# A change to a kernel

A Trainium2 kernel in raw Bass. Each change is traced through the code before it is run; then its result is given, and at the end why.

## The inputs

From the reference program:

~~~python
D_MODEL = 1024
BATCH = 1
SEQ = 256
DEPTH = 2
CHUNK = 64
GDN_HEADS = 8
GDN_DK = 128
GDN_DV = 128
GDN_CONV = 4
GDN_QK = GDN_HEADS * GDN_DK
GDN_V = GDN_HEADS * GDN_DV
GDN_IN = 2 * GDN_QK + 2 * GDN_V + 2 * GDN_HEADS
GDN_DT_MIN = 1e-3
GDN_DT_MAX = 1e-1
S5_GROUP = 16
S5_GROUPS = D_MODEL // S5_GROUP
S5_STATE = 64
S5_DT_MIN = 1e-3
S5_DT_MAX = 1e-1
D_FF = 11 * D_MODEL // 4
N_EXPERTS = 8
TOP_K = 2
D_FF_EXPERT = D_FF // 2
N_EVEN = (DEPTH + 1) // 2
N_ODD = DEPTH // 2
ALPHA = (2 * DEPTH) ** 0.25
BETA_INIT = (8 * DEPTH) ** -0.25
LN_EPS = 1e-5
NORM_EPS = 1e-6
DEPTH_2 = 1
MIX_WIDTH = D_MODEL
POOL_WIDTH = MIX_WIDTH // 2
POOL_WINDOWS = (2, 4, 8, 16)
N_POOL_GROUPS = len(POOL_WINDOWS)
POOL_GROUP = POOL_WIDTH // N_POOL_GROUPS
NA_WIDTH = MIX_WIDTH - POOL_WIDTH
NA_HEAD_DIM = 64
NA_HEADS = NA_WIDTH // NA_HEAD_DIM
GRID_W = 64
WIN_ROWS = 8
WIN_COLS = 16
COL_BLOCK = 16
COL_BAND = 2 * WIN_COLS
N_COL_BLOCKS = GRID_W // COL_BLOCK
D_FF_2 = 4 * D_MODEL
EPS = 1e-6
def setup_inputs(seed=0):
    out = dict(first_inputs(seed))
    for name, value in second_inputs(seed + 1).items():
        if name != "x":
            out[name + "_2"] = value
    return out
def setup_inputs(seed=0):
    import zlib
    import numpy as np
    out = dict(_drawn_inputs(seed))
    spreads = {}
    factors = {'gdn_norm_g': 8.0,
     's5_lam_re': 64.0,
     's5_lam_im': 21.404,
     's5_log_dt': 23.218,
     's5_b_re': 34.46,
     's5_b_im': 4.076,
     's5_c_re': 46.272,
     's5_c_im': 38.592,
     'moe_b_router': 8.0,
     'norm_mix_g_2': 4.599,
     'norm_mlp_g_2': 3.384,
     'final_g_2': 8.265}
    for name, (base, spread) in spreads.items():
        noise = np.random.default_rng([zlib.crc32(name.encode()), seed]).standard_normal(out[name].shape)
        drawn = base * np.exp(spread * noise) if base else spread * noise
        out[name] = jnp.asarray(drawn.astype(out[name].dtype))
    for name, factor in factors.items():
        out[name] = (out[name] * factor).astype(out[name].dtype)
    return out
~~~

## The kernel

This version passes the check below. Parts that the changes do not touch are left out, as marked.

~~~python
from contextlib import ExitStack
import numpy as np
import concourse.bass as bass
from concourse import mybir
P = 128
F32 = mybir.dt.float32
ALU = mybir.AluOpType
ACT = mybir.ActivationFunctionType
AX = mybir.AxisListType.X
SEQ, DM = 256, 1024
NT = SEQ // P
KT = DM // P
# ... lines 13 to 15 left out
FE = 1408
# ... lines 17 to 25 left out
EC = 4
EW1, EW2 = FE // EC, DM // EC
EK = KT // EC
ESLAB = EK * FE
SLOTS, ST = 96, 3
MAX_PASS = -(-SEQ // SLOTS)
ER = EW1 - 2 * P
EXPERTS = 8
# ... lines 34 to 46 left out
C_ID, C_TRI, C_LOW, C_ONE, C_REV, C_LV = 0, 1, 2, 3, 4, 5
LEVELS = 7
C_M0 = C_LV
C_EYE = C_LV + LEVELS
C_IOTA = C_EYE + 1
N_CONST = C_IOTA + 1
def shape_constants():
# ... lines 54 to 66 left out
    const = np.concatenate([np.asarray(m, np.float32) for m in mats], axis=1)
# ... lines 68 to 77 left out
    return const, pool, mask
def build(nc, A, out):
    with ExitStack() as ctx:
        def sb(name, shape):
            return ctx.enter_context(nc.sbuf_tensor(name, shape, F32))
        def sem(name):
            return ctx.enter_context(nc.semaphore(name))
        xres = sb("xres", [P, NT, DM])
        xT = sb("xT", [P, KT, SEQ])
        const = sb("const", [P, N_CONST, P])
        norm_w = sb("norm_w", [P, 2, DM])
        small = sb("small", [P, 896])
        arena = sb("arena", [P, 44288])
        banks = [ctx.enter_context(nc.psum_tensor(f"bank{i}", [P, 512], F32)) for i in range(8)]
        def region(off, *dims, parts=P):
            n = int(np.prod(dims))
            ap = arena[0:parts, off:off + n]
            if len(dims) == 1:
                return ap
            names = "abcde"[:len(dims)]
            return ap.rearrange(f"p ({' '.join(names)}) -> p {' '.join(names)}",
                                **{n: d for n, d in zip(names[1:], dims[1:])})
# ... lines 100 to 110 left out
        def mat(i):
            return const[:, i, :]
        def over(ap, n):
            return ap[:, None, :].broadcast_to((ap.shape[0], n, ap.shape[1]))
        def four(bank):
            return bank[:, :].rearrange("p (a b) -> p a b", a=4)
        ident = mat(C_ID)
        stats, mv, rstd, shift = vec(NT, 2, 6), vec(NT, 2), vec(NT), vec(NT)
        eps_ln, eps_rms, one_c, zero_c = vec(1), vec(1), vec(1), vec(1)
# ... lines 120 to 124 left out
        root, q_scale, v_scale, k_scale = vec(NT, 16), vec(NT, 8), vec(NT, 8), vec(NT, 8)
        router_b, logits, top, gate = vec(8), vec(NT, 8), vec(NT, 8), vec(NT, 8)
        rank, etop = vec(NT, 8), vec(NT, 2)
        w8, rho8 = vec(2, PAIRS), vec(PAIRS)
# ... lines 129 to 134 stand in the diff
        token_rows = ctx.enter_context(nc.sbuf_tensor("token_rows", [P, 2 * NT], mybir.dt.int32))
        nmax, psum_p = vec(2, 2), vec(2, 2)
        d_small = vec(PAIRS)
        vrows = xT[0:101, 0, 0:128]
# ... lines 139 to 149 left out
        out_w = [region(o_, 2, DM) for o_ in (6144, 22600, 16384, 20480)]
# ... lines 151 to 155 left out
        f1 = [region(6144 * i, KT, FC * P) for i in range(FF_SETS)]
        f3 = [region(6144 * i + 2048, KT, FC * P) for i in range(FF_SETS)]
        f2 = [region(6144 * i + 4096, FC, DM) for i in range(FF_SETS)]
        hT = region(18432, 2, FC, SEQ)
        hsil = region(19456, 2, SEQ)
        m_up_at = [17920, 23552, 29184, 0]
# ... lines 162 to 177 stand in the diff
        KD = region(39424, PIECE, P, parts=2 * GC)
        skip = region(40448, 4, GC, parts=2 * GC)
        Bb = region(40576, 2, PAIRS, GC)
        Ct = region(41600, 2, PAIRS, GC)
# ... lines 182 to 186 left out
        lam_raw = region(31232, 2, STATE, parts=32)
        lam_raw2 = region(31360, 2, STATE, parts=32)
# ... lines 189 to 201 left out
        s5_in_w = [region(o_, 4, DM) for o_ in (0, 6144)]
        u_r = region(37376, PAIRS // 2, SUB, GC)
        y_sb = region(0, 2, SUB, 4 * GC)
        hidT = region(2048, KT, SEQ)
# ... lines 206 to 214 left out
        glu = [region(o_, KT, 512) for o_ in (29184, 33280, 8192, 12288)]
        gsig = region(37376, NT, DM)
# ... lines 217 to 224 left out
        in2 = [region(o_, KT, 512) for o_ in (20480, 24576, 28672, 16384)]
        out2 = [region(4096 * c, 4, DM) for c in range(2)]
# ... lines 227 to 230 left out
        mix_g = region(14848 + GRID, DM)
# ... lines 232 to 236 left out
        slots = nc.dram_tensor("slot_rows", (MAX_PASS * EXPERTS + 1, SLOTS, DM), F32, kind="Internal").ap()
        k_dram = nc.dram_tensor("k_scratch", (2 * GC, PAIRS, 2 * P), F32, kind="Internal").ap()
        x_loaded, const_loaded, vecs_loaded = sem("x_loaded"), sem("const_loaded"), sem("vecs_loaded")
        normw_loaded, small_loaded = sem("normw_loaded"), sem("small_loaded")
# ... lines 241 to 272 left out
        glu_done, sig_done, glu_read = sem("glu_done"), sem("sig_done"), sem("glu_read")
        route_done, route_read, route_a = sem("route_done"), sem("route_read"), sem("route_a")
        chosen_ready, place_done, passes_ready = sem("chosen_ready"), sem("place_done"), sem("passes_ready")
        m_loaded = [sem(f"expert_slabs{i}_loaded") for i in range(2 * EC)]
        routed, gath_done, xg_ready = sem("routed"), sem("gather_done"), sem("xg_ready")
        rows_moved, xrow_loaded, x_mixed = sem("rows_moved"), sem("expert_rows_loaded"), sem("x_mixed")
        y_stored, y_fetched = sem("y_stored"), [sem(f"y_fetched{n}") for n in range(NT)]
        m_up, m_sil, m_h, m_hT = sem("expert_up"), sem("expert_silu"), sem("expert_h"), sem("expert_hT_ready")
        m_slab, m_y = sem("expert_slab_used"), sem("expert_y")
        m_yread_a, m_yread_v = sem("expert_y_by_scalar"), sem("expert_y_by_vector")
# ... lines 283 to 335 left out
        def s5_pool(pool, link):
# ... lines 337 to 341 left out
            for gh in range(2):
                half = slice(64 * gh, 64 * gh + 64)
                pool.dma_start(dts[half], bass.AP(A["s5_log_dt"].tensor, 32 * gh, [[0, 64], [1, 32]])).then_inc(s5_loaded, 16)
# ... lines 345 to 374 left out
        def _(sp):
            ident_in = A["shape_const"].rearrange("p (a b) -> p a b", b=P)
            sp.dma_start(const[:, 0:1], ident_in[:, 0:1]).then_inc(x_loaded, 16)
            sp.dma_start(xres[:], A["x"][0].rearrange("(n p) d -> p n d", p=P)).then_inc(x_loaded, 16)
            w_in = A["gdn_w_in"][0].rearrange("(k p) f -> p k f", p=P)
            for b in range(8):
# ... lines 381 to 383 left out
                if b == 0:
                    sp.dma_start(const[:, 1:N_CONST], ident_in[:, 1:N_CONST]).then_inc(const_loaded, 16)
# ... lines 386 to 420 left out
            sp.wait_ge(xrow_loaded, 16)
# ... lines 422 to 429 left out
            for i, c in enumerate((0, 2, 1, 3)):
# ... lines 431 to 433 left out
            def expert_loads(e, k, first=False):
                w1e, w3e = (A[f"moe_w{i}"][0][bass.ds(e, 1)].rearrange("e (p k) f -> p (e k) f", p=P) for i in (1, 3))
                w2e = A["moe_w2"][0][bass.ds(e, 1)].rearrange("e (p x) d -> p (e x) d", p=P)
                for s in range(EC):
                    if not first:
                        if s < EC - 1:
                            sp.wait_ge(m_slab, k * 3 + s - 2)
                        else:
                            sp.wait_ge(m_up, k * 6)
                    elif s >= EC - 2:
                        sp.wait_ge(glu_done, 2 * s + 2)
                    sp.dma_start(m1[s], w1e[:, EK * s:EK * s + EK]).then_inc(m_loaded[s], 16)
                    sp.dma_start(m3[s], w3e[:, EK * s:EK * s + EK]).then_inc(m_loaded[s], 16)
                for q in range(EC):
                    if not first:
                        sp.wait_ge(m_y, k * (EC + 2) + q - 5) if q < EC - 1 else sp.wait_ge(m_y, k * (EC + 2))
# ... lines 450 to 465 stand in the diff
            sp.wait_ge(p_done, 12)
            w_up = A["w_up_2"][0].rearrange("(k p) f -> p k f", p=P)
            for i in range(4):
# ... lines 469 to 482 left out
        def _(pool):
            count = [0]
            def link(ins):
                count[0] += 1
                ins.then_inc(chain_p, 1)
                pool.wait_ge(chain_p, count[0])
# ... lines 489 to 492 left out
            pool.dma_start(region(38984, KT, 16), A["gdn_w_in"][0].rearrange("(k p) f -> p k f", p=P)[:, :, 4096:4112]).then_inc(ba_w_loaded, 16)
# ... lines 494 to 496 left out
            def norm_load(slot, name, off):
                pool.dma_start(norm_w[:, slot, :], every(A[name], DM, off)).then_inc(normw_loaded, 16)
# ... lines 499 to 503 left out
            for j in range(4):
                pool.wait_ge(dec_a, 2 * (j + 1))
                s = slice(4 * j, 4 * j + 4)
                nc.gpsimd.tensor_tensor(decL[:, s, :], decL[:, s, :], over(mat(C_LOW), 4), ALU.mult).then_inc(dec_ready, 1)
                nc.gpsimd.tensor_tensor(decT[:, s, :], decT[:, s, :], over(mat(C_TRI), 4), ALU.mult).then_inc(dec_ready, 1)
# ... lines 509 to 512 left out
            norm_load(0, "ln_g", DM)
            norm_load(1, "ln_b", DM)
            for n in (2, 3):
                pool.wait_ge(norm_done, 4 * n)
                norm_load(0, "ln_g", n * DM)
                norm_load(1, "ln_b", n * DM)
            slot_rows = slots.rearrange("a s d -> (a s) d")
            pool.wait_ge(xrow_loaded, 16)
            pool.wait_ge(routed, 2)
# ... lines 522 to 544 stand in the diff
                    src = bass.AP(A["rpb_2"].tensor, (7 + i - r) * 31 - 48, [[1, GRID], [15 * 31, AH], [1, GRID]])
                    dst = bias[GRID * (r % 2):GRID * (r % 2) + GRID, r // 2, :, GRID * i:GRID * i + GRID]
                    pool.dma_start(dst, src).then_inc(b2_loaded, 16)
            pool.dma_start(amask, A["shape_mask"]).then_inc(b2_loaded, 16)
# ... lines 549 to 554 left out
            for n in range(NT):
                v = bias[:, n].rearrange("p h (i k) -> p (h i) k", k=GRID)
                ins = nc.gpsimd.tensor_tensor(v, v, over(amask, AH * 4), ALU.add)
                ins.then_inc(bias_ready, 1)
        @block.vector
        def _(dve):
            V_ = nc.vector
            count = [0]
            def link(ins):
                count[0] += 1
                ins.then_inc(chain_v, 1)
                dve.wait_ge(chain_v, count[0])
            for c, val in ((eps_ln, LN_EPS), (eps_rms, EPS), (one_c, 1.0), (zero_c, 0.0)):
# ... lines 568 to 570 left out
            def take_x(n, at=None):
                j = 3 * n
                bank = at[j % 2] if at else banks[4 + j]
                dve.wait_ge(xt_tr, 4 * seen_xt[0] + j + 1)
                V_.tensor_copy(xT[:, 4 * (j % 2):4 * (j % 2) + 4, P * n:P * n + P], four(bank)).then_inc(xt_v, 1)
# ... lines 576 to 585 left out
            V_.tensor_tensor(tmp_a, ba[:, :, 8:16], over(dt_b, NT), ALU.add).then_inc(ba_v, 1)
# ... lines 587 to 589 left out
            link(V_.tensor_tensor(tmp_a, tmp_a, tmp_b, ALU.add))
# ... lines 591 to 619 left out
            def key_products(j):
# ... lines 621 to 629 left out
                V_.tensor_tensor(D[:, s], D[:, s], over(ident, 4), ALU.add).then_inc(kq_read, 1)
# ... lines 631 to 654 left out
            for lv in range(1, LEVELS):
                for j in range(4):
# ... lines 657 to 659 left out
                    V_.tensor_tensor(QT[:, s], four(banks[j % 2]), over(mat(C_LV + lv), 4), ALU.mult).then_inc(lv_qe, 1)
# ... lines 661 to 715 left out
            def affine(signal, n):
# ... lines 717 to 724 left out
                for hf in range(2):
                    V_.scalar_tensor_tensor(halves[hf], halves[hf], rstd[:, n:n + 1], b_[hf], ALU.mult, ALU.add).then_inc(norm_done, 1)
# ... lines 727 to 815 left out
            def s5_skip_blocks(j, i):
# ... lines 817 to 823 left out
                V_.tensor_tensor(kd_piece[:, :, 0:GC], kd_piece[:, :, 0:GC], skip, ALU.add).then_inc(kd_ready, 1)
# ... lines 825 to 860 left out
            for n in (1, 2, 4, 8, 16):
# ... lines 862 to 869 left out
                link(V_.tensor_tensor(new_im, t1, t0, ALU.add))
# ... lines 871 to 876 left out
            for j in range(NPIECE):
# ... lines 878 to 885 left out
                V_.tensor_tensor(turned[:, 0], turned[:, 0], cross[:, 1], ALU.add)
                link(V_.tensor_tensor(turned[:, 1], turned[:, 1], cross[:, 0], ALU.subtract))
                link(V_.tensor_tensor_scan(flat(scanned), decay8[:, j].rearrange("p r a n -> p (r a n)"), flat(turned), 0.0, ALU.mult, ALU.add))
# ... lines 889 to 892 left out
                link(V_.tensor_tensor(E[:, 1, pr, 1:NSUB], turned[:, 1, :, 0:NSUB - 1], cross[:, 0, :, 0:NSUB - 1], ALU.add))
                V_.memset(scratch1, 0.0).then_inc(h_ready, 1)
            gated = [0]
            def gated_products(n, hf):
                dve.wait_ge(sig_done, 2 * n + hf + 1)
                v = gsig[:, n, 512 * hf:512 * hf + 512]
                V_.tensor_tensor(v, banks[2 * hf + n][:, :], v, ALU.mult).then_inc(glu_read, 1)
                gated[0] += 1
                dve.wait_ge(glu_read, gated[0])
# ... lines 902 to 904 left out
            link(V_.tensor_tensor(logits, banks[0][:, 0:16].rearrange("p (n e) -> p n e", n=NT), over(router_b, NT), ALU.add))
            mine = logits[:, :, :, None].broadcast_to((P, NT, 8, 8))
            other = logits[:, :, None, :].broadcast_to((P, NT, 8, 8))
            tri = mat(C_EYE)[:, 32:96].rearrange("p (a b) -> p a b", a=8)[:, None].broadcast_to((P, NT, 8, 8))
            V_.tensor_tensor(cmp_b, other, mine, ALU.is_gt)
            link(V_.tensor_tensor(cmp_a, other, mine, ALU.is_equal))
            link(V_.tensor_tensor(cmp_a, cmp_a, tri, ALU.mult))
            link(V_.tensor_tensor(cmp_a, cmp_a, cmp_b, ALU.add))
            link(V_.tensor_reduce(rank, cmp_a, AX, ALU.add))
            V_.tensor_scalar(chosen, rank, 2.0, None, ALU.is_lt).then_inc(chosen_ready, 1)
# ... lines 915 to 920 left out
            dve.wait_ge(chosen_ready, 1)
            link(V_.tensor_tensor(place, banks[1][:, 0:16].rearrange("p (n e) -> p n e", n=NT), chosen, ALU.mult))
            for n in range(NT):
# ... lines 924 to 936 stand in the diff
            link(V_.tensor_tensor(row_of, row_of, place, ALU.add))
            link(V_.tensor_scalar(place, place, 2.0 * SLOTS, turns_on, ALU.is_gt, ALU.mult))
            link(V_.tensor_tensor(row_of, row_of, place, ALU.add))
            link(V_.tensor_scalar(rank[:, 0], mat(C_IOTA)[:, 0:8], float(SLOTS), None, ALU.mult))
            link(V_.tensor_tensor(row_of, row_of, over(rank[:, 0], NT), ALU.add))
            link(V_.tensor_tensor(row_of, row_of, chosen, ALU.mult))
            V_.tensor_reduce(rows_f[:, 0], row_of, AX, ALU.max)
            link(V_.tensor_reduce(rows_f[:, 1], row_of, AX, ALU.add))
            link(V_.tensor_tensor(rows_f[:, 1], rows_f[:, 1], rows_f[:, 0], ALU.subtract))
            link(V_.tensor_tensor(rank, row_of, rows_f[:, 0][:, :, None].broadcast_to((P, NT, 8)), ALU.is_equal))
            link(V_.tensor_scalar(rows_f, rows_f, -1.0, None, ALU.add))
            V_.tensor_copy(token_rows[:, :], rows_f.rearrange("p a b -> p (a b)")).then_inc(routed, 1)
            dve.wait_ge(route_a, 1)
            link(V_.tensor_scalar(etop[:, :, 1:2], etop[:, :, 1:2], 1.0, None, ALU.add))
            link(V_.reciprocal(etop[:, :, 1:2], etop[:, :, 1:2]))
            link(V_.tensor_tensor(gate, gate, etop[:, :, 1:2].broadcast_to((P, NT, 8)), ALU.mult))
            link(V_.tensor_tensor(gate, gate, chosen, ALU.mult))
            link(V_.tensor_tensor(row_of, gate, rank, ALU.mult))
# ... lines 955 to 978 stand in the diff
                dve.wait_ge(loaded, count)
                V_.scalar_tensor_tensor(dst[:, n], xres[:, n], rstd[:, n:n + 1], weight, ALU.mult, ALU.mult).then_inc(norm_done, 2)
            def add_products(n, done, count):
                for hf in range(2):
                    dve.wait_ge(done, count(hf))
                    v = xres[:, n, 512 * hf:512 * hf + 512]
                    last = V_.tensor_tensor(v, banks[2 * n + hf][:, :], v, ALU.add)
# ... lines 986 to 1054 left out
        def _(act):
            A_ = nc.scalar.activation
            count = [0]
            def link(ins):
                count[0] += 1
                ins.then_inc(chain_a, 1)
                act.wait_ge(chain_a, count[0])
            seen_xt = [0]
            def take_x(n, at=None):
                j = n + 1
                bank = at[j % 2] if at else banks[4 + j]
                act.wait_ge(xt_tr, 4 * seen_xt[0] + j + 1)
                nc.scalar.copy(xT[:, 4 * (j % 2):4 * (j % 2) + 4, P * n:P * n + P], four(bank)).then_inc(xt_a, 1)
# ... lines 1068 to 1071 left out
            def gates():
# ... lines 1073 to 1076 left out
                A_(tmp_b, tmp_b, ACT.Ln, bias=one_c).then_inc(ba_a, 1)
# ... lines 1078 to 1097 left out
            for b in range(6):
                for m in range(4 * b, 4 * b + 4):
# ... lines 1100 to 1103 left out
                    nc.scalar.copy(pre[:, m, CONV - 1:], src).then_inc(pre_ready, 1)
# ... lines 1105 to 1120 left out
            for i in range(4 * (LEVELS - 2)):
                j = i % 4
                act.wait_ge(d_tr, 5 + i)
                nc.scalar.copy(D[:, 4 * j:4 * j + 4], four(banks[4 + j % 2])).then_inc(d_evac, 1)
# ... lines 1125 to 1158 left out
            def take_w(j, ri):
                if j == 0:
                    act.wait_ge(kz_stored, 64)
                    act.wait_ge(xrow_loaded, 16)
                    act.wait_ge(bb_ready, 1)
                for h4 in range(2):
                    act.wait_ge(w_tr, 4 * j + 2 * ri + h4 + 1)
                    nc.scalar.copy(W1T[:, ri, PIECE * j + 4 * h4:PIECE * j + 4 * h4 + 4], four(banks[6 + h4])).then_inc(w_in, 1)
            for m in range(FC * FF_CHUNKS):
# ... lines 1168 to 1173 left out
                if m == S5_FIRST - 2:
                    act.wait_ge(kz_stored, 64)
                    act.dma_start(slots.rearrange("a s d -> s a d"),
                                  kzero[0:SLOTS, None, :].broadcast_to((SLOTS, MAX_PASS * EXPERTS + 1, DM))).then_inc(xrow_loaded, 16)
# ... lines 1178 to 1195 left out
            for i in (1, 3):
                act.wait_ge(u_done, i + 1)
                nc.scalar.copy(u_r[:, :, 2 * i:2 * i + 2], by_group(banks[i])).then_inc(ur_a, 1)
            for j in (1, 3):
                act.wait_ge(u_tr, j + 1)
                nc.scalar.copy(U[:, 4 * j:4 * j + 4].rearrange("p a b c -> p (a b c)"), banks[4 + j][:, :]).then_inc(u_a, 1)
            for j in range(NPIECE):
                for ri in range(2):
                    act.wait_ge(e_done, 2 * j + ri + 1)
                    src = banks[(2 * j + ri) % 4][:, :].rearrange("p (a b c) -> p a b c", a=8, b=2)
                    for gh in range(2):
                        half = slice(64 * gh, 64 * gh + 64)
                        last = nc.scalar.copy(E[half, ri, 8 * j:8 * j + 8], src[half, :, gh])
                    last.then_inc(e_read, 1)
            def take_y(j):
# ... lines 1211 to 1213 left out
                nc.scalar.copy(y_sb[:, j % 2].rearrange("p s (d c) -> p d s c", c=GC),
# ... lines 1215 to 1230 left out
                    A_(gsig[:, n, 512 * hf:512 * hf + 512], banks[4 + 2 * hf + n][:, :], ACT.Sigmoid, bias=zero_c).then_inc(sig_done, 1)
                layer_norm(n)
                take_x(n, (banks[4], banks[6]))
            act.wait_ge(route_read, 1)
# ... lines 1235 to 1248 stand in the diff
                    nc.scalar.copy(ysb[:, t], bank[:, 0:EW2]).then_inc(m_yread_a, 1)
                act.wait_ge(m_yread_a, k * 2 + 4)
                act.wait_ge(m_yread_v, k + 2)
# ... lines 1252 to 1259 stand in the diff
            for n in range(NT):
                layer_norm(n)
                act.wait_ge(norm_done, 14 + 4 * n)
                mean_square(n)
# ... lines 1264 to 1289 left out
        def _(pe):
            mm = nc.tensor.matmul
            def transpose(dst, src):
                k = src.shape[0]
# ... lines 1294 to 1299 stand in the diff
                    if normed is not None:
                        pe.wait_ge(norm_done, 2 * normed + j + 1)
                    bank = at[j % 2] if at else banks[4 + j]
                    for i in range(4):
                        c = 4 * (j % 2) + i
                        last = transpose(four(bank)[:, i], src[:, n, P * c:P * c + P])
# ... lines 1306 to 1310 left out
            def t_form(bank, w, m, x=xT, at=0):
                for k in range(KT):
                    last = mm(bank[:, at:at + SEQ], w[:, k, P * m:P * m + P], x[:, k, :], start=(k == 0), stop=(k == KT - 1))
                return last
            def half_form(bank, w, m, n, at=0):
                for k in range(KT):
                    last = mm(bank[:, at + P * n:at + P * n + P], w[:, k, P * m:P * m + P], xT[:, k, P * n:P * n + P], start=(k == 0), stop=(k == KT - 1))
                return last
            def token_major(bank, x, w, n, k0=0, total=KT):
                nk = w.shape[1]
                for k in range(nk):
                    last = mm(bank, x[:, k0 + k, P * n:P * n + P], w[:, k], start=(k0 + k == 0), stop=(k0 + k == total - 1))
# ... lines 1323 to 1329 left out
            def gate_product():
                w_ba = region(38984, KT, 16)
# ... lines 1332 to 1335 left out
            def cumulated_g():
                pe.wait_ge(g_ready, 1)
                pe.wait_ge(vec_ok, 1)
                mm(banks[3][:, 0:16], mat(C_TRI), g.rearrange("p a b -> p (a b)"), start=True, stop=True).then_inc(grow_done, 1)
                for j in range(4):
                    for b in range(4 * j, 4 * j + 4):
                        gcol = g.rearrange("p a b -> p (a b)")[:, b:b + 1]
                        last = mm(four(banks[4 + j])[:, b % 4], gcol.broadcast_to((P, P)), mat(C_TRI), start=True, stop=True)
                    last.then_inc(grow_done, 1)
            def square_sums(i):
# ... lines 1346 to 1348 left out
                for hh in range(2):
                    for n in range(NT):
                        at = 8 * (16 * n + 2 * i + hh)
                        last = mm(banks[5][:, at:at + 8], sq[:, i, SEQ * hh + P * n:SEQ * hh + P * n + P], mat(C_ONE)[:, 0:8], start=True, stop=True)
                last.then_inc(ss_ready, 1)
            def in_product(m):
# ... lines 1355 to 1357 left out
                if m < 16:
                    bank = banks[m % 3]
                    if m >= 3:
                        pe.wait_ge(pre_ready, m - 2)
                elif m < 24:
                    bank = banks[6 + m % 2]
                    pe.wait_ge(dec_a, 10) if m < 18 else pe.wait_ge(pre_ready, m - 1)
                else:
                    bank = z_bank[m]
                t_form(bank, region(4096 * (b % 4), KT, 512), m % 4).then_inc(in_tile, 1)
# ... lines 1368 to 1468 left out
            def each(j, bank, pairs, sem_=rec):
# ... lines 1470 to 1603 left out
            for c in range(1, FF_CHUNKS):
                arrived(pe, ("ffn_w3", c))
                for m in range(FC * c, FC * c + FC):
# ... lines 1607 to 1610 left out
                    t_form(banks[4 + m % 2], f3[c % FF_SETS], m % FC, at=SEQ).then_inc(up_done, 1)
# ... lines 1612 to 1650 left out
            def y_piece(j):
# ... lines 1652 to 1655 left out
                for d in range(4):
                    dst = four(banks[4 + j % 2])[:, d]
                    for ri in range(2):
                        for a2 in range(2):
                            pr = PIECE * j + 4 * a2 + d
                            for gh in range(2):
                                half = slice(64 * gh, 64 * gh + 64)
                                mm(dst[64 * a2 + 32 * gh:64 * a2 + 32 * gh + 32], E[half, ri, pr], V[half, ri, pr, 1:SUB + 1].rearrange("p k c -> p (k c)"),
                                   start=(ri == 0), stop=False, skip_group_check=True)
                    for a2 in range(2):
                        pr = PIECE * j + 4 * a2 + d
                        for gh in range(2):
                            last = mm(dst[64 * a2 + 32 * gh:64 * a2 + 32 * gh + 32], U[:, pr % 16, 2 * gh + pr // 16], T[j][:, gh, 4 * a2 + d],
# ... lines 1669 to 1687 left out
            def glu_product(n, hf, c):
                arrived(pe, ("glu", 2 * hf + c))
                for i, k in enumerate((0, 4, 1, 5, 2, 6, 3, 7)):
                    if hf == n == c == 0 and k == 3:
                        pe.wait_ge(hid_ready, 16)
                    last = mm(banks[4 * c + 2 * hf + n][:, :], hidT[:, k, P * n:P * n + P], glu[2 * hf + c][:, k], start=(i == 0), stop=(i == KT - 1))
                last.then_inc(glu_done, 1)
            for counter, n in ((m_yread_a, 2), (m_yread_v, 1), (y_stored, 64)):
                pe.sem_inc(counter, n)
            for n, hf in ((0, 0), (0, 1), (1, 0)):
                glu_product(n, hf, 0)
                glu_product(n, hf, 1)
            turn_x(xres, 0, 4, (banks[4], banks[6]))
            glu_product(1, 1, 0)
            need_x()
# ... lines 1703 to 1708 stand in the diff
            pe.wait_ge(chosen_ready, 1)
            mm(banks[1][:, 0:8], mat(C_TRI), chosen[:, 0], start=True, stop=True)
            mm(banks[1][:, 8:16], mat(C_TRI), chosen[:, 1], start=True, stop=False)
            mm(banks[1][:, 8:16], mat(C_ONE), chosen[:, 0], start=False, stop=True)
            mm(banks[1][:, 16:24], mat(C_ONE), chosen[:, 0], start=True, stop=False)
            mm(banks[1][:, 16:24], mat(C_ONE), chosen[:, 1], start=False, stop=True).then_inc(place_done, 1)
            pe.wait_ge(routed, 1)
            for i in range(2):
                for c in range(4):
                    for n in range(NT):
                        last = mm(banks[6 + i][:, SLOTS * c:SLOTS * c + SLOTS], xres[:, n, 4 * i + c:DM:KT], pick[:, n],
# ... lines 1720 to 1761 stand in the diff
            token_major(banks[0][:, :], xT, in2[0], 0).then_inc(p_done, 1)
            arrived(pe, ("in2", 1))
            for m in range(2):
                half_form(banks[4 + m], in2[1], m, 0)
# ... lines 1766 to 1783 left out
            for gi in range(4):
                if gi >= 2:
                    pe.wait_ge(pool_read, gi - 1)
                for n in range(NT):
                    last = mm(banks[6 + gi % 2][:, 0:SEQ], u2[:, n, P * gi:P * gi + P], poolw[:, n, gi], start=(n == 0), stop=(n == 1))
                last.then_inc(pool_done, 1)
            for gi in range(4):
# ... lines 1791 to 1793 left out
                mm(banks[6 + gi % 2][:, 0:SEQ], wpool[:, gi], poolT[:, gi], start=True, stop=True).then_inc(mix_done, 1)
# ... lines 1795 to 1797 left out
            def scores(hp):
                for n in range(NT):
# ... lines 1800 to 1802 left out
                    for e in range(2):
                        pp = slice(64 * e, 64 * e + 64)
                        mm(banks[2 * n + e][:, 0:SEQ], q2[pp, hp, P * n:P * n + P], k2[pp, hp, :], start=True, stop=False)
                    for e in range(2):
                        last = mm(banks[2 * n + e][:, 0:SEQ], mat(C_REV), bias[:, n, 2 * hp + e], start=False, stop=True)
# ... lines 1808 to 1891 left out
~~~

## The check

Each version is built for the chip and then run in the instruction-level simulator with its race detector on. The run must end, and the outputs must be finite and agree with the reference within bounds. A version can fail by a data race, a semaphore race, a deadlock, NaN or inf, wrong values, a read of memory that it has not written, or a refusal by the build. The simulator fills memory that was never written with NaN and refuses most reads of bytes that still belong to an earlier tile. The race detector takes semaphore waits and drains, with what follows from them, as order. Queue order serves between TensorE's matmuls and transposes, except in the row-tile case below; on another engine it does not order a compute instruction's write after an earlier compute instruction's read, whatever the distance. It also counts as data races, when nothing orders them, two engines on one PSUM bank and 32-partition quadrant, reads included; two matmuls from different row tiles of one tiling mode into one bank and quadrant; and two Pool instructions in which different Q7 cores both read or both write the same 16 partitions, the cores being counted from each operand's start partition. A wait on an engine's compute instruction covers its earlier compute instructions. Most reads of SBUF or PSUM bytes last written under another tensor's name are refused, padding included.

## Change 1, to the kernel above

~~~diff
--- before.py
+++ after.py
@@ -129,6 +129,7 @@
         w_router = vec(KT, 8)
         chosen = vec(NT, 8)
         place, row_of = vec(NT, 8), vec(NT, 8)
+        row_in, gate_else = row_of[:, 0, 0:NT], row_of[:, 1, 0:NT]
         rows_f, gate_of, pool_pad = vec(2, NT), vec(2, NT), vec(1)
         passes_f, scratch1 = vec(1), vec(1)
         passes = ctx.enter_context(nc.sbuf_tensor("passes", [P, 1], mybir.dt.int32))
@@ -162,16 +163,17 @@
         m1 = [region(o_, EK, FE) for o_ in m_up_at]
         m3 = [region(o_ + ESLAB, EK, FE) for o_ in m_up_at]
         m2 = [region(5632 + 3 * DM * q, 3, DM) for q in range(EC)]
-        xg = region(34816, KT, SLOTS)
+        xg = region(34816, ST, KT, 32)
         msil = region(35584, ST, EW1)
         y_first = region(36640, NT, DM)
         mh = region(38688, ST, EW1)
         mhT = region(39840, ST, EW1)
-        xrow = region(40992, DM, parts=SLOTS)
+        xrow = region(40992, ST, EW2)
+        y_turn = region(40960, DM, parts=SLOTS)
+        back = region(43008, SEQ, parts=SLOTS)
         pick = region(42016, NT, SLOTS)
         ysb = region(42208, ST, EW2)
         cmp_a, cmp_b = region(43008, NT, 8, 8), region(43136, NT, 8, 8)
-        y_last = region(32768, NT, DM)
         V = region(19968, 2, PAIRS, 9, GC)
         W1T = region(29184, 2, PAIRS, P)
         Wp = region(37376, 2, PIECE, SUB, GC)
@@ -450,16 +452,14 @@
                     sp.dma_start(m2[q][:, 0:min(3, FE_T - 3 * q)], w2e[:, 3 * q:min(3 * q + 3, FE_T)]).then_inc(m_loaded[EC + q], 16)
             expert_loads(0, 0, first=True)
             sp.wait_ge(passes_ready, 1)
-            n_pass = sp.value_load(passes[0:1, 0:1], min_val=1, max_val=MAX_PASS)
-            with sp.Fori(1, n_pass * EXPERTS) as k:
+            n_more = sp.value_load(passes[0:1, 0:1], min_val=0, max_val=MAX_PASS - 1)
+            with sp.Fori(1, n_more * EXPERTS + EXPERTS) as k:
                 expert_loads(k % EXPERTS, k)
-            sp.wait_ge(m_slab, n_pass * (EXPERTS * 3))
+            sp.wait_ge(m_slab, n_more * (EXPERTS * 3) + EXPERTS * 3)
             w_in2 = A["w_in_2"][0].rearrange("(k p) f -> p k f", p=P)
             for i in range(4):
-                if i == 2:
-                    sp.wait_ge(m_y, n_pass * (EXPERTS * (EC + 2)))
-                    for n in range(NT):
-                        sp.wait_ge(y_fetched[n], 16)
+                if i == 3:
+                    sp.wait_ge(m_y, n_more * (EXPERTS * (EC + 2)) + EXPERTS * (EC + 2))
                 load(sp, ("in2", i), i, in2[i], w_in2[:, :, 512 * i:512 * i + 512])
             for c in range(2):
                 load(sp, ("out2", c), 4 + c, out2[c], rows(A["w_out_2"][0], 4 * c, 4))
@@ -522,23 +522,28 @@
             for i in range(2 * NT):
                 pool.indirect_dma_start(slot_rows, bass.IndirectOffsetOnAxis(ap=token_rows[:, i:i + 1], axis=0), xres[:, i % NT], None).then_inc(rows_moved, 16)
             pool.wait_ge(passes_ready, 1)
-            n_pass = pool.value_load(passes[0:1, 0:1], min_val=1, max_val=MAX_PASS)
+            n_more = pool.value_load(passes[0:1, 0:1], min_val=0, max_val=MAX_PASS - 1)
             pool.wait_ge(rows_moved, 64)
             pool.wait_ge(gath_done, 2)
             for n in range(NT):
                 link(nc.gpsimd.tensor_scalar(xres[:, n], xres[:, n], ALPHA, None, ALU.mult))
-            pool.wait_ge(y_stored, n_pass * (64 * EXPERTS))
+            pool.wait_ge(y_stored, n_more * (64 * EXPERTS) + 64 * EXPERTS)
             link(nc.gpsimd.tensor_tensor(pool_pad, zero_c, zero_c, ALU.add))
             pool.wait_ge(routed, 3)
             for n in range(NT):
                 pool.indirect_dma_start(y_first[:, n], None, slot_rows, bass.IndirectOffsetOnAxis(ap=token_rows[:, NT + n:NT + n + 1], axis=0)).then_inc(rows_moved, 16)
             pool.wait_ge(rows_moved, 96)
-            for n in range(NT):
-                link(nc.gpsimd.tensor_scalar(y_first[:, n], y_first[:, n], gate_of[:, 1, n:n + 1], None, ALU.mult))
+            def mix_rows(n, weight):
+                link(nc.gpsimd.tensor_scalar(y_first[:, n], y_first[:, n], weight[:, n:n + 1], None, ALU.mult))
                 nc.gpsimd.tensor_tensor(xres[:, n], xres[:, n], y_first[:, n], ALU.add).then_inc(x_mixed, 1)
-            pool.wait_ge(routed, 4)
-            for n in range(NT):
-                pool.indirect_dma_start(y_last[:, n], None, slot_rows, bass.IndirectOffsetOnAxis(ap=token_rows[:, n:n + 1], axis=0)).then_inc(y_fetched[n], 16)
+            for n in range(NT):
+                mix_rows(n, gate_of[:, 1])
+                pool.wait_ge(x_mixed, n + 1)
+                pool.wait_ge(routed, 4)
+                pool.indirect_dma_start(y_first[:, n], None, slot_rows, bass.IndirectOffsetOnAxis(ap=token_rows[:, n:n + 1], axis=0)).then_inc(y_fetched[n], 16)
+            for n in range(NT):
+                pool.wait_ge(y_fetched[n], 16)
+                mix_rows(n, gate_else)
             pool.dma_start(mix_g, every(A["norm_mix_g_2"], DM)).then_inc(small_loaded, 16)
             for r in range(4):
                 for i in range(4):
@@ -924,13 +929,14 @@
                 last = V_.tensor_scalar(pick[:, n], mat(C_IOTA)[:, 0:SLOTS], 1.0, place[:, n, 0:1], ALU.add, ALU.is_equal)
             last.then_inc(routed, 1)
             link(V_.tensor_reduce(passes_f, banks[1][:, 16:24], AX, ALU.max))
-            link(V_.tensor_scalar(scratch1, passes_f, 2.0 * SLOTS, 1.0, ALU.is_gt, ALU.add))
+            link(V_.tensor_scalar(scratch1, passes_f, 2.0 * SLOTS, 0.0, ALU.is_gt, ALU.add))
             link(V_.tensor_scalar(passes_f, passes_f, float(SLOTS), scratch1, ALU.is_gt, ALU.add))
             V_.tensor_copy(passes[:, :], passes_f).then_inc(passes_ready, 1)
             def take_tokens(k, first, second):
                 for i, bank in ((0, first), (1, second)):
                     dve.wait_ge(gath_done, k * 2 + i + 1)
-                    V_.tensor_copy(xg[:, 4 * i:4 * i + 4].rearrange("p a b -> p (a b)"), bank[:, 0:4 * SLOTS]).then_inc(xg_ready, 1)
+                    V_.tensor_copy(xg[:, :, 4 * i:4 * i + 4].rearrange("p t x i -> p x t i"),
+                                   bank[:, 0:4 * SLOTS].rearrange("p (x t i) -> p x t i", x=4, t=ST)).then_inc(xg_ready, 1)
             take_tokens(0, banks[6], banks[7])
             turns_on = float((EXPERTS - 1) * SLOTS)
             link(V_.tensor_scalar(row_of, place, float(SLOTS), turns_on, ALU.is_gt, ALU.mult))
@@ -955,24 +961,42 @@
             V_.tensor_reduce(gate_of[:, 0], row_of, AX, ALU.add)
             link(V_.tensor_tensor(gate, gate, row_of, ALU.subtract))
             V_.tensor_reduce(gate_of[:, 1], gate, AX, ALU.add).then_inc(routed, 1)
-            n_pass = dve.value_load(passes[0:1, 0:1], min_val=1, max_val=MAX_PASS)
-            with dve.Fori(0, n_pass * EXPERTS) as k:
+            n_more = dve.value_load(passes[0:1, 0:1], min_val=0, max_val=MAX_PASS - 1)
+            link(V_.tensor_scalar(scratch1, passes_f, -float(EXPERTS * SLOTS), -float((EXPERTS - 1) * SLOTS), ALU.mult, ALU.add))
+            link(V_.tensor_scalar(row_in, rows_f[:, 0], scratch1, None, ALU.add))
+            V_.scalar_tensor_tensor(gate_else, row_in, 0.0, gate_of[:, 0], ALU.is_lt, ALU.mult)
+            for n in range(NT):
+                last = V_.tensor_scalar(pick[:, n], mat(C_IOTA)[:, 0:SLOTS], row_in[:, n:n + 1], gate_of[:, 0, n:n + 1], ALU.is_equal, ALU.mult)
+            last.then_inc(routed, 1)
+            def at(k, each, more):
+                return n_more * (EXPERTS * each) + ((EXPERTS - 1) * each + more) if k is None else k * each + more
+            def inner_rows(k):
                 for t in range(ST):
-                    dve.wait_ge(m_sil, k * ST + t + 1)
-                    dve.wait_ge(m_up, k * 6 + 2 * t + 2)
+                    dve.wait_ge(m_sil, at(k, ST, t + 1))
+                    dve.wait_ge(m_up, at(k, 6, 2 * t + 2))
                     V_.tensor_tensor(mh[:, t].rearrange("p (x f) -> p f x", x=FE_T), msil[:, t].rearrange("p (f x) -> p f x", x=FE_T),
                                      banks[2 * t + 1][:, 0:EW1].rearrange("p (f x) -> p f x", x=FE_T), ALU.mult).then_inc(m_h, 1)
-                    dve.wait_ge(m_h, k * ST + t + 1)
+                    dve.wait_ge(m_h, at(k, ST, t + 1))
                     V_.transpose(mhT[:, t], mh[:, t]).then_inc(m_hT, 1)
-                take_tokens(k + 1, banks[0], banks[1])
+            with dve.Fori(0, n_more * EXPERTS + (EXPERTS - 1)) as k:
+                inner_rows(k)
+                dve.wait_ge(xrow_loaded, k * 64 + 80)
+                V_.transpose(xg[:, :, :], xrow[:, :, :].rearrange("p t (f x) -> p t x f", x=KT)).then_inc(xg_ready, 2)
                 dve.wait_ge(y_stored, k * 64 + 64)
                 dve.wait_ge(m_y, k * (EC + 2) + EC + 1)
                 V_.tensor_copy(ysb[:, 1], banks[7][:, 0:EW2]).then_inc(m_yread_v, 1)
-            dve.wait_ge(routed, 3)
+            inner_rows(None)
+            dve.wait_ge(gath_done, 3)
+            V_.tensor_copy(back, banks[0][0:SLOTS, 0:SEQ]).then_inc(xg_ready, 1)
+            for t, bank in enumerate((banks[6], banks[7], banks[4])):
+                dve.wait_ge(m_y, at(None, EC + 2, EC + t))
+                for q in (2, 3):
+                    last = V_.tensor_copy(y_turn[32 * t:32 * t + 32, EW2 * q:EW2 * q + EW2], bank[32 * q:32 * q + 32, 0:EW2])
+                last.then_inc(m_yread_v, 1)
             def last_rows(n, hf):
-                dve.wait_ge(x_mixed, n + 1)
-                dve.wait_ge(y_fetched[n], 16)
-                return y_last[:, n, 512 * hf:512 * hf + 512], gate_of[:, 0, n:n + 1]
+                dve.wait_ge(x_mixed, n + 3)
+                dve.wait_ge(gath_done, 4 + 2 * n + hf)
+                return banks[2 * n + hf][:, :], one_c
             def rms_norm(n, dst, weight, loaded, count):
                 scalar_step()
                 link(V_.reciprocal(rstd[:, n:n + 1], rstd[:, n:n + 1]))
@@ -1235,14 +1259,19 @@
             A_(gate, gate, ACT.Exp, bias=zero_c)
             A_(etop[:, :, 1], etop[:, :, 0], ACT.Exp, bias=zero_c).then_inc(route_a, 1)
             act.wait_ge(passes_ready, 1)
-            n_pass = act.value_load(passes[0:1, 0:1], min_val=1, max_val=MAX_PASS)
+            n_more = act.value_load(passes[0:1, 0:1], min_val=0, max_val=MAX_PASS - 1)
             act.wait_ge(rows_moved, 64)
-            with act.Fori(0, n_pass * EXPERTS) as k:
-                act.wait_ge(gath_done, k * 2 + 2)
-                act.dma_start(xrow, slots[bass.ds(k + 1, 1)].rearrange("a s d -> (a s) d")).then_inc(xrow_loaded, 16)
+            def at(k, each, more):
+                return n_more * (EXPERTS * each) + ((EXPERTS - 1) * each + more) if k is None else k * each + more
+            def gates_of_experts(k):
                 for t in range(ST):
-                    act.wait_ge(m_up, k * 6 + 2 * t + 1)
+                    act.wait_ge(m_up, at(k, 6, 2 * t + 1))
                     A_(msil[:, t], banks[2 * t][:, 0:EW1], ACT.Silu, bias=zero_c).then_inc(m_sil, 1)
+            with act.Fori(0, n_more * EXPERTS + (EXPERTS - 1)) as k:
+                act.wait_ge(xg_ready, k * 2 + 2)
+                for q in range(EC):
+                    act.dma_start(xrow[32 * q:32 * q + 32], slots[bass.ds(k + 1, 1), :, EW2 * q:EW2 * q + EW2].rearrange("a (t i) d -> i (a t) d", i=32)).then_inc(xrow_loaded, 16)
+                gates_of_experts(k)
                 act.wait_ge(y_stored, k * 64 + 64)
                 for i, (t, bank) in enumerate(((0, banks[6]), (2, banks[4]))):
                     act.wait_ge(m_y, k * (EC + 2) + EC + t)
@@ -1252,8 +1281,13 @@
                 for q in range(EC):
                     act.dma_start(slots[bass.ds(k, 1), :, EW2 * q:EW2 * q + EW2].rearrange("a (t i) d -> i (a t) d", i=32),
                                   ysb[32 * q:32 * q + 32]).then_inc(y_stored, 16)
-            act.wait_ge(y_stored, n_pass * (64 * EXPERTS) + 64)
-            act.sem_inc(routed, 1)
+            gates_of_experts(None)
+            act.wait_ge(xg_ready, at(None, 2, 2))
+            for t, bank in enumerate((banks[6], banks[7], banks[4])):
+                act.wait_ge(m_y, at(None, EC + 2, EC + t))
+                for q in (0, 1):
+                    last = nc.scalar.copy(y_turn[32 * t:32 * t + 32, EW2 * q:EW2 * q + EW2], bank[32 * q:32 * q + 32, 0:EW2])
+                last.then_inc(m_yread_a, 1)
             def mean_square(n):
                 link(A_(region(39936 + 1024 * n, 1024), xres[:, n], ACT.Square, bias=zero_c, accum_out=mv[:, n, 1:2]))
                 A_(rstd[:, n:n + 1], mv[:, n, 1:2], ACT.Sqrt, bias=eps_rms, scale=1.0 / DM).then_inc(norm_a, 1)
@@ -1294,6 +1328,9 @@
                 if dst.shape[0] < P:
                     return mm(dst, src, const[0:k, C_ID, 0:k], start=True, stop=True)
                 return nc.tensor.transpose(dst, src, const[0:k, C_ID, 0:k])
+            def keep_warm(bank, times):
+                for _ in range(times):
+                    mm(bank[:, :], ident, const[:, 0:4].rearrange("p a b -> p (a b)"), start=True, stop=True)
             turned = [0]
             def turn_x(src, n, normed=None, at=None):
                 for j in (2 * n, 2 * n + 1):
@@ -1703,6 +1740,8 @@
             pe.wait_ge(small_loaded, 64)
             token_major(banks[0][:, 0:8], xT, w_router, 0)
             glu_product(1, 1, 1)
+            pe.wait_ge(glu_read, 3)
+            keep_warm(banks[1], 6)
             turn_x(xres, 1, 4, (banks[4], banks[6]))
             need_x()
             token_major(banks[0][:, 8:16], xT, w_router, 1).then_inc(route_done, 1)
@@ -1720,42 +1759,57 @@
                                   start=(n == 0), stop=(n == 1))
                 last.then_inc(gath_done, 1)
             pe.wait_ge(passes_ready, 1)
-            n_pass = pe.value_load(passes[0:1, 0:1], min_val=1, max_val=MAX_PASS)
-            with pe.Fori(0, n_pass * EXPERTS) as k:
-                pe.wait_ge(xg_ready, k * 2 + 2)
+            n_more = pe.value_load(passes[0:1, 0:1], min_val=0, max_val=MAX_PASS - 1)
+            def at(k, each, more):
+                return n_more * (EXPERTS * each) + ((EXPERTS - 1) * each + more) if k is None else k * each + more
+            def expert_up(k):
+                pe.wait_ge(xg_ready, at(k, 2, 2))
                 for s in range(EC):
-                    pe.wait_ge(m_loaded[s], (k + 1) * 32)
+                    pe.wait_ge(m_loaded[s], at(k, 32, 32))
                     for t in range(ST):
                         if s == 0 and t == 2:
-                            pe.wait_ge(m_yread_a, k * 2 + 2)
-                            pe.wait_ge(m_yread_v, k + 1)
+                            pe.wait_ge(m_yread_a, at(k, 2, 2))
+                            pe.wait_ge(m_yread_v, at(k, 1, 1))
                         for i, w in ((2 * t, m1[s]), (2 * t + 1, m3[s])):
                             for kk in range(EK):
                                 for q in range(EC):
-                                    last = mm(banks[i][32 * q:32 * q + 32, 0:EW1], xg[:, EK * s + kk, 32 * t:32 * t + 32], w[:, kk, EW1 * q:EW1 * q + EW1],
+                                    last = mm(banks[i][32 * q:32 * q + 32, 0:EW1], xg[:, t, EK * s + kk], w[:, kk, EW1 * q:EW1 * q + EW1],
                                               start=(s == 0 and kk == 0), stop=(s == EC - 1 and kk == EK - 1))
                             if s == EC - 1:
                                 last.then_inc(m_up, 1)
                     if s < EC - 1:
                         last.then_inc(m_slab, 1)
-                pe.wait_ge(m_hT, k * ST + 1)
-                pe.wait_ge(xrow_loaded, k * 16 + 32)
-                for i in range(2):
-                    for c in range(4):
-                        last = transpose(banks[i][:, SLOTS * c:SLOTS * c + SLOTS], xrow[:, 4 * i + c:DM:KT])
-                    last.then_inc(gath_done, 1)
+            def expert_down(k):
                 y_bank = (banks[6], banks[7], banks[4])
                 for c in range(EC):
-                    pe.wait_ge(m_loaded[EC + c], (k + 1) * 16)
+                    pe.wait_ge(m_loaded[EC + c], at(k, 16, 16))
                     for t in range(ST):
                         if c == 0:
-                            pe.wait_ge(m_hT, k * ST + t + 1)
+                            pe.wait_ge(m_hT, at(k, ST, t + 1))
                         for x in range(3 * c, min(3 * c + 3, FE_T)):
                             for q in range(EC):
                                 last = mm(y_bank[t][32 * q:32 * q + 32, 0:EW2], mhT[:, t, 32 * x:32 * x + 32], m2[c][:, x % 3, EW2 * q:EW2 * q + EW2],
                                           start=(x == 0), stop=(x == FE_T - 1))
                         if c == EC - 1 or t == ST - 1:
                             last.then_inc(m_y, 1)
+            with pe.Fori(0, n_more * EXPERTS + (EXPERTS - 1)) as k:
+                expert_up(k)
+                expert_down(k)
+            expert_up(None)
+            pe.wait_ge(routed, 4)
+            pe.wait_ge(m_hT, at(None, ST, 1))
+            for n in range(NT):
+                last = mm(banks[0][0:SLOTS, P * n:P * n + P], pick[:, n], ident, start=True, stop=True)
+            last.then_inc(gath_done, 1)
+            expert_down(None)
+            pe.wait_ge(xg_ready, at(None, 2, 3))
+            pe.wait_ge(m_yread_a, at(None, 2, 5))
+            for n in range(NT):
+                for hf in range(2):
+                    if hf == 1 and n == 0:
+                        pe.wait_ge(m_yread_v, at(None, 1, 4))
+                    mm(banks[2 * n + hf][:, :], back[:, P * n:P * n + P], y_turn[:, 512 * hf:512 * hf + 512], start=True, stop=True).then_inc(gath_done, 1)
+            keep_warm(banks[6], 7)
             turn_x(h2n, 0, 7)
             need_x()
             arrived(pe, ("in2", 0))
~~~

### Trace

1. Hunks in order.
- Names: `row_in, gate_else` are slices of `row_of`.
- Regions: `xg` becomes (ST,KT,32); `xrow` is now 128 partitions at 40992; `y_turn` at 40960 and `back` at 43008 are new; `y_last` is gone.
- sp: `n_more` counts extra passes; the `m_y` wait moves from i==2 to i==3, and the `y_fetched` waits go.
- Pool: the last-row fetch reuses `y_first`, `mix_rows` runs twice, `routed` 4 is still awaited, and `mix_g` is loaded afterwards.
- DVE: `passes_f` starts at 0; `xg` is permuted; `pick` is rewritten and `routed` incremented; the last expert is peeled; `back` and `y_turn` are copied out of PSUM.
- ACT: four `xrow` DMAs per trip, a peeled tail, and `act.sem_inc(routed, 1)` with its `y_stored` wait removed.
- PE: `keep_warm`; `expert_up/expert_down`; peeled last expert; four new products with `gath_done`.

2. Region bytes, in elements: EW1 = 352, EW2 = 256, ESLAB = 2816. `m2[q]` starts at 5632+3072q, so `m2[3]` is at 14848. FE_T is EW1/32 = 11, so slab 3 loads min(3, 2) = 2 rows, 14848..16896. `mhT` ends at 39840+1056 = 40896, below `y_turn` (40960..41984). `pick` is 42016..42208, `ysb` 42208..42976, `back` 43008..43264 over the dead `cmp_a/cmp_b`. `y_turn` overlaps `xrow` (40992..41760) only.

3. Does a `y_turn` write overtake the last read of `xrow`? Let K = 8·n_more+7 be the loop trips. `xg_ready` is 2 from `take_tokens` plus 2 per trip, 2K+2. ACT waits `at(None, 2, 2)` = 2K+2, after the last transpose. DVE reaches its own copies only after `gath_done` 3, which PE gives after waiting 2K+2. Ordered.

4. Is the new transpose right? In quadrant q, block (t,x) holds in[i, f] = slot 32t+i, column 256q+8f+x. The output at partition 32q+f is then column 8p+x, the same layout as `xres[:, n, 4 * i + c:DM:KT]`. The wait `k * 64 + 80` is 16 from the zeroing DMA plus 64 per trip; trip 0 needs 80, a middle trip 3 needs 272. That is the full sum, so partial completions cannot meet it. `xg` is overwritten after `inner_rows(k)` has waited for `m_up` 6k+6, PE's last read. Good.

5. `gath_done`: 2 from the first gather, 3 after `back`, then 4..7 for the four products; `last_rows` waits 4+2n+hf. `m_yread_a` is 2+2K before the tail and +3 = 2K+5; `m_yread_v` is 1+K and +3 = K+4. PE waits for exactly these before the products in banks 0..3, so counts and bank readers match. `keep_warm(banks[6], 7)` follows those waits too.

6. `row_in`: the base of the last slot block is (8·n_more+7)·96, and scratch1 = -768·n_more - 672. `passes_f` is 0..2 from the two `is_gt` terms. `row_in` overwrites `row_of` after `tensor_reduce(gate_of[:, 0], row_of)`, and a linked DVE instruction stands between them. `gate_else` is zero for tokens in the peeled block, whose slot rows still hold finite inputs. Values agree.

7. The removed block next. `act.wait_ge(y_stored, n_pass * ... + 64)` then `act.sem_inc(routed, 1)` made the fourth `routed` mean "every expert's output is stored", which needs the last `m_y`. Now the fourth comes from the DVE `pick` rewrite, before its loop. `pool.wait_ge(routed, 4)` therefore says nothing about the last expert.

8. What else holds Pool? `y_stored` at 64·8·n_more+512: PE's initial 64 plus 64 per trip over 8·n_more+7 trips is exactly that, so it passes once expert K-1's rows are stored. The peeled expert K stores nothing. The other waits are `rows_moved`, `x_mixed` (its own) and `y_fetched` (its own DMAs). None comes from PE's peeled expert.

9. So does any later Pool line touch bytes the peeled expert uses? Directly after `mix_rows(n, gate_else)` stands `pool.dma_start(mix_g, every(A["norm_mix_g_2"], DM))`, with `mix_g = region(14848 + GRID, DM)`. GRID's assignment is left out, but `dst = bias[GRID * (r % 2):GRID * (r % 2) + GRID, ...` puts two GRID blocks in 128 partitions, so GRID is at most 64 (the reference has `GRID_W = 64`). `mix_g` covers 14912..15936, inside the loaded part of `m2[3]`, 14848..16896.

10. Who uses those bytes then? sp loads `m2[3]` for expert K in `expert_loads(k % EXPERTS, k)` (last k = 8·n_more+7), behind `sp.wait_ge(m_y, k * (EC + 2))`, meaning PE finished expert K-1. PE reads them in `expert_down(None)` at c = 3, x = 9 and 10. The Pool DMA is ordered neither after sp's load nor after PE's read, and neither waits for it. With n_more = 0: Pool passes `y_stored` 512 after expert 6, while PE is in expert 7.

11. Could the sp side close it? sp waits `m_y` at i == 3 for in2[3], but that holds sp only; Pool waits on no sp load there. The Trainium skill, on DMA, says that the ordering an author has is the completion semaphore, and nothing else orders DMAs across engines. No semaphore joins these. In the old code, `routed` 4 followed by `y_fetched` carried the order.

12. The bias DMAs that follow may hit live bytes too; their region is left out, so nothing is claimed. sp's other loads hold: in2[0..2] (20480..32768) lie under `m_slab`-released slabs, and in2[3] and `out2` come after the final `m_y`.

13. `y_first` reuse: the second fetch waits `x_mixed` n+1 after the Pool reads, and the final add waits `x_mixed` n+3. Closed.

14. Weighing: counts, banks and arithmetic hold. The unordered `mix_g` DMA against the peeled expert's `m2[3]` load and matmul reads exists on every schedule as a missing order, and a race detector should report it before any overwritten weights become wrong values. The forecast is a data race.

Verdict before the run: it fails with a data race (chance of passing: 6 in 100).

### Result

The version failed with a data race.

~~~text
RaceCondition: Single-core race (core 0)
WRITE(arena) without proper synchronization with prior op READ(arena) which is PE instruction #4692, but this WRITE is only synchronized with PE instructions through #4373. The current op is SDMA packets on SWDGE queue 0 (qPoolDynamic) engines 0,1,2,3,4,5,6,7,8,9,10,11,12,13,14,15 (#42 on engine 0).
Prior Instruction I-6117 :  PE Matmult out=[dt.float32@bank4_set:[[512, 32], [1, 256]]] in=[dt.float32@arena_set+14848:[[44288, 128], [1, 256]], dt.float32@arena_set+40832:[[44288, 128], [1, 32]]] start_tensor_calc=False stop_tensor_calc=False tile_size=(128, 32) tile_position=(0, 0) 
Current Instruction I-588 :  PL DMACopy out=[dt.float32@arena_set+14912:[[44288, 128], [1, 1024]]] in=[dt.float32@norm_mix_g_2_set:[[0, 128], [1, 1024]]] queue=qPoolDynamic mode=Copy oob_is_err=True cce_op=AluOpType.bypass single_packet=False ant_dge_precooked=False  update:S[small_loaded]+=16
~~~

## Trying a fix

Steps 9 and 10 found it: the writer I-588 is Pool's `mix_g` load at arena 14912; the reader I-6117 is PE #4692, the `m2[3]` matmul at 14848 into bank4. Pool is ordered only through #4373. It needs a wait on PE after its last arena reads.

~~~diff
--- before.py
+++ after.py
@@ -545,4 +545,5 @@
                 pool.wait_ge(y_fetched[n], 16)
                 mix_rows(n, gate_else)
+            pool.wait_ge(gath_done, 7)
             pool.dma_start(mix_g, every(A["norm_mix_g_2"], DM)).then_inc(small_loaded, 16)
             for r in range(4):
~~~

`gath_done` reaches 7 (2 + 1 + 4) at PE's last product, after `expert_down(None)` and its `m_loaded` waits, so the `m2` load and reads precede `mix_g`. The wait also covers PE's reads of `back` and `y_turn`, which the bias DMAs may overlap. No cycle appears: those products need DVE's `routed` 4 and the copies by DVE and ACT, nothing later from Pool. The risk left is a second fault in left-out regions or bank uses, hidden by this one. Chance of passing: 77 in 100.

The patched version passed the check.

The pass confirms that waiting for PE clears the reported race; the patched version was not run on a chip. The patch cures it with more order than the reported race needs: counts 5 to 7 give up the DMAs' overlap with three final products. "after its last arena reads" is false: PE later reads `in2[0]`; its last `m2[3]` read suffices. That the bias DMAs "may overlap" `back` and `y_turn` guesses at left-out lines.

## Why change 1 failed

The deciding rule is the Trainium skill's (Trainium Architecture — The Big Picture): engines run in parallel and synchronize only through semaphores. Before the change, `act.wait_ge(y_stored, n_pass * (64 * EXPERTS) + 64)` ahead of `act.sem_inc(routed, 1)` put Pool's fourth `routed` after the last expert's stores, and so after PE's last weight reads. A chip could also overwrite weights before PE reads them (not run).

The trace in hindsight. Steps 7 to 10 decided it: the lost meaning of `routed` 4, the `y_stored` count, and the overlap of `mix_g` with `m2[3]`. The run's address gives GRID = 64, which step 9 partly took from the reference because its assignment is left out.

False details:
- Step 2, `y_turn` "overlaps `xrow` (40992..41760) only": `region(39936 + 1024 * n, 1024)` at n = 1 is 40960..41984, exactly `y_turn`.
- Step 5, `gath_done` is "3 after `back`": the `pick` product gives 3, and the copy into `back` waits for it.
- Step 5, PE waits "for exactly these before the products in banks 0..3": the `banks[0]` product precedes the `m_yread_v` wait.
- Step 8, "The other waits are": the list leaves out, among others, `gath_done` 2 and the `chain_p` waits; its conclusion holds, as neither comes from PE's peeled expert.
- Step 11, "`routed` 4 followed by `y_fetched` carried the order": the old Pool stream never waited on `y_fetched`; `routed` 4 alone held it.

Step 12's bias doubt stays open for the failing version; in the patched version the new wait precedes those DMAs too.

To carry over. When a loop's last trip is peeled and its store dropped, list every wait that stood for that trip's end. For each later instruction or DMA that relied on one of them, check that some remaining chain of waits still orders it after the peeled trip's conflicting reads and writes of the same bytes.
